# A change to a kernel

A Trainium2 kernel in raw Bass. Each change is traced through the code before it is run; then its result is given, and at the end why.

## The inputs

From the reference program:

~~~python
D_MODEL = 1024
BATCH = 1
SEQ = 256
DEPTH = 2
HEAD_DIM = 64
Q_BLOCK = 128
EPS = 1e-6
NEG = -1e30
NUM_BUCKETS = 32
MAX_DISTANCE = 128
BIAS_HEADS = 16
NSA_HEADS = 8
NSA_KV_HEADS = 2
NSA_GROUP = NSA_HEADS // NSA_KV_HEADS
CMP_BLOCK = 32
CMP_STRIDE = 16
CMP_HIDDEN = 128
SEL_BLOCK = 64
SEL_TOPN = 16
WINDOW = 512
FORCE_BONUS = 1e3
DIFF_HEADS = 4
DIFF_VDIM = 2 * HEAD_DIM
MOBA_HEADS = 16
MOBA_BLOCK = 256
MOBA_TOPK = 3
MOBA_QCHUNK = 32
D_FF = 4 * D_MODEL
NSA_Q = NSA_HEADS * HEAD_DIM
NSA_KV = NSA_KV_HEADS * HEAD_DIM
NSA_GATES = 3 * NSA_HEADS
DIFF_QK = DIFF_HEADS * 2 * HEAD_DIM
DIFF_V = DIFF_HEADS * DIFF_VDIM
D_MIX = NSA_Q + DIFF_V
EVEN_SIZES = (NSA_Q,) + (NSA_KV,) * 6 + (NSA_GATES, DIFF_QK, DIFF_QK, DIFF_V)
EVEN_PROJ = sum(EVEN_SIZES)
ODD_PROJ = 3 * MOBA_HEADS * HEAD_DIM
ODD_MIX = MOBA_HEADS * HEAD_DIM
F32 = jnp.float32
GDN_HEADS = 6
GDN_DK = 64
GDN_DV = 64
GDN_CONV = 5
GDN_CHUNK = 64
GDN_QK_W = GDN_HEADS * GDN_DK
GDN_W = GDN_HEADS * GDN_DV
def setup_inputs(seed=0):
    out = dict(first_inputs(seed))
    for name, value in second_inputs(seed + 1).items():
        if name != "x":
            out[name + "_2"] = value
    return out
def setup_inputs(seed=0):
    import zlib
    import numpy as np
    out = dict(_drawn_inputs(seed))
    spreads = {}
    factors = {'ev_cmp_pos_k': 8.0,
     'gdn_norm_g_2': 5.764,
     'mla_q_norm_g_2': 8.0,
     'mla_kv_norm_g_2': 8.0,
     'rwkv_a0_2': 3.675,
     'rwkv_ln_g_2': 6.671,
     'rwkv_ln_b_2': 7.28,
     'final_norm_g_2': 2.832}
    for name, (base, spread) in spreads.items():
        noise = np.random.default_rng([zlib.crc32(name.encode()), seed]).standard_normal(out[name].shape)
        drawn = base * np.exp(spread * noise) if base else spread * noise
        out[name] = jnp.asarray(drawn.astype(out[name].dtype))
    for name, factor in factors.items():
        out[name] = (out[name] * factor).astype(out[name].dtype)
    return out
~~~

## The kernel

This version passes the check below. Parts that the changes do not touch are left out, as marked.

~~~python
import math
from contextlib import ExitStack
import numpy as np
import concourse.bass as bass
from concourse import mybir
F32 = mybir.dt.float32
I32 = mybir.dt.int32
ALU = mybir.AluOpType
ACT = mybir.ActivationFunctionType
AX = mybir.AxisListType
ADD, SUB, MUL, MAX, MIN = ALU.add, ALU.subtract, ALU.mult, ALU.max, ALU.min
P = 128
S = 256
T = S // P
D = 1024
# ... lines 16 to 23 left out
C_ID, C_ONE, C_BLK, C_TRI = 0, 128, 256, 384
C_SI = 640
C_E, C_L = 1152, 1155
C_NE, C_NL = 1158, 1160
C_I16, C_S16 = 1164, 1196
C_MP = (1228, 1244, 1276)
C_MQ = (1340, 1404)
C_ML = (1468, 1532)
C_B16 = 1852
C_FRQ = 1980
C_ROWOK = C_FRQ + 16
C_EPS = C_ROWOK + 2
C_N = C_EPS + 4
def shape_constants():
    c = np.zeros((P, C_N), np.float32)
    j = np.arange(P)[:, None]
    i = np.arange(P)[None, :]
    c[:, C_ID:C_ID + P] = j == i
    c[:, C_ONE:C_ONE + P] = 1
    c[:, C_BLK:C_BLK + P] = (j // 64) == (i // 64)
    for d, (inc, strict) in enumerate(((j <= i, j < i), (j >= i, j > i))):
        c[:, C_TRI + d * P:C_TRI + (d + 1) * P] = inc
        c[:, C_SI + 2 * d * P:C_SI + (2 * d + 1) * P] = strict
        c[:, C_SI + (2 * d + 1) * P:C_SI + (2 * d + 2) * P] = inc
    r, k = j % 16, np.arange(16)[None, :]
    c[:, C_B16:C_B16 + P] = j // 16 == i // 16
    c[:, C_I16:C_I16 + 16] = k == r
    c[:, C_I16 + 16:C_I16 + 32] = 15 - k == r
    c[:, C_S16:C_S16 + 16] = k > r
    c[:, C_S16 + 16:C_S16 + 32] = 15 - k < r
    for n, m in enumerate((16, 32, 64)):
        early, row, k = j % (2 * m) < m, j % m, np.arange(m)[None, :]
        c[:, C_E + n:C_E + n + 1], c[:, C_L + n:C_L + n + 1] = early, ~early
        c[:, C_MP[n]:C_MP[n] + m] = np.where(early, k <= row, k >= row)
        if n < 2:
            c[:, C_NE + n:C_NE + n + 1], c[:, C_NL + n:C_NL + n + 1] = -1.0 * early, -1.0 * ~early
            own = 64 * (j // 64) + np.arange(64)[None, :]
            c[:, C_MQ[n]:C_MQ[n] + 64] = (j // m == own // m) & np.where(early, j >= own, j <= own)
            c[:, C_ML[n]:C_ML[n] + 64] = (j // (2 * m) == own // (2 * m)) & (j // m != own // m)
    c[:, C_FRQ:C_FRQ + 16] = np.float32(10000.0) ** (-np.arange(16, dtype=np.float32) / np.float32(16))
    for t in range(T):
        c[:, C_ROWOK + t] = (t * P + np.arange(P)) >= 31
# ... lines 66 to 69 left out
    rel = np.arange(384) - 128
    n = np.maximum(rel, 0)
    large = 16 + (np.log(np.maximum(n, 1).astype(np.float32) / 16) / np.float32(math.log(8.0)) * 16).astype(np.int32)
    bucket = np.where(n < 16, n, np.minimum(large, 31))
    oh = np.zeros((32, 768), np.float32)
    oh[bucket, np.arange(384)] = rel >= 0
    oh[:, 384:] = np.where(rel >= 0, 0, 8 * NEG)
# ... lines 77 to 79 left out
QT, KCVC, KST, KD = _b1, _b1 + 1024, _b1 + 1536, _b1 + 2048
# ... lines 81 to 125 left out
class Pairs:
    def __init__(self, st):
        g = st == "g"
        self.H = H = 6 if g else 4
        self.NS = 2 * H
        self.M, self.ST, self.XT = (GM, P, XTG) if g else (RM4, 512, XTR)
        self.LT, self.MH, self.LS = (GLT, GLT + 768, 64) if g else (RM4 + 4096, RM4 + 4096 + 64, 512)
        self.QT = self.XT
        self.A, self.X, self.TMP, self.VT16 = (self.XT + 256 * H + n * 64 * H for n in range(4))
# ... lines 135 to 142 stand in the diff
UU = TX + 6144
RINGS = {"short": (0, 1, 2, 3, 4, 5), "five": (0, 1, 2, 3, 4), "hold": (5,), "long": (6, 7), "unit": (0, 1, 2, 3), "fill": (4, 5)}
UNITS = ([("sel", h) for h in range(8)] + [("win", h) for h in range(8)] + [("diff0", h) for h in range(4)] + [("diff1", h) for h in range(4)],
         [("moba", h) for h in range(16)])
FILL = ({**{i: 2 if i < 10 else 3 for i in range(14)}, 14: 4, 15: 4, 16: 4, 17: 4, 21: 3, 22: 3, 23: 2, 24: 2, 25: 2},
        {**{i: 5 for i in range(6)}, 6: 2, 7: 4, 8: 4, 9: 4, 10: 4, 12: 3, 13: 2, 14: 3, 15: 2, 16: 2, 17: 2})
PIECE_AT = ({3: 0, 7: 1, 11: 2, 13: 3, 15: 4, 17: 5}, {1: 0, 3: 1, 4: 2, 6: 3, 8: 4, 10: 5})
HALF_AT = (20, 12)
def TXB(kind, n):
    return TX + 3072 * (n % 2)
def MIX(L):
    return _mix0 if L < 2 else MIXB
# ... lines 155 to 166 left out
_INS = ["x", "bias_table", "norm_mix", "norm_mlp", "norm_final", "mlp_w1", "mlp_w2", "ev_w_in", "ev_w_out",
# ... lines 168 to 171 left out
        "rwkv_k_k_2", "rwkv_k_a_2", "rwkv_r_k_2", "rwkv_ln_g_2", "rwkv_ln_b_2", "w_out_2", "final_norm_g_2"]
# ... lines 173 to 181 left out
    def up(self, name, *key, by=1):
        s = self.sem(name)
        self.value[name] += by
        assert (name,) + key not in self.table, (name, key)
        self.table[(name,) + key] = self.last = self.value[name]
        return s, by
    def at(self, name, *key):
        s = self.sem(name)
        return s, (self.known[(name,) + key] if self.known else 1)
def view(t, off, *dims, p0=0, np_=P):
    w = t.shape[1]
    return bass.AP(t, p0 * w + off, [[w, np_]] + [list(x) for x in dims])
def program(nc, a, out, known=None):
    ctx = ExitStack()
    with ctx:
        C = Counts(nc, ctx, known)
        up, at = C.up, C.at
# ... lines 199 to 201 left out
        ps = ctx.enter_context(nc.psum_tensor("banks", [P, 8 * 512], F32))
# ... lines 203 to 206 left out
        cst = sb("consts", C_N)
        cols = sb("columns", 2 * P)
        rows = sb("row_params", 2680)
# ... lines 210 to 213 left out
        R = sb("region", R_N)
# ... lines 215 to 220 left out
        R_SUB, R_GN, R_LNG, R_LNB, R_FIN, R_AL, R_DT, R_LAM = 0, 128, 256, 768, 1280, 2304, 2328, 2352
        def cc(c, n=1):
            return cst[:, c:c + n]
        IDENT = cst[:, C_ID:C_ID + P]
# ... lines 225 to 238 left out
        for L in range(4):
# ... lines 240 to 253 left out
        slot_of = {key: n % SLOTS for n, (key, _) in enumerate(plan)}
# ... lines 255 to 263 left out
        def _(sp):
# ... lines 265 to 269 left out
            for n, (key, parts) in enumerate(plan):
# ... lines 271 to 276 left out
                if n == 3:
                    sp.dma_start(cst[:, C_ONE:C_EPS], a["const_masks"][:, C_ONE:C_EPS]).then_inc(*up("constants_in", 0, by=16))
                if n >= SLOTS:
                    sp.wait_ge(*at(*freed_by.get(plan[n - SLOTS][0], ("bank_full",))))
                for i, (dst, src) in enumerate(parts):
                    dst = bass.AP(slabs, dst.offset + slot * SLAB, dst.ap)
                    sp.dma_start(dst, src).then_inc(*up(f"first_slab_half{i}_in" if n == 0 else f"slab_in_slot{slot}", *key, i, by=16))
            for t in range(T):
                for half in range(2):
                    sp.wait_ge(*at("result_ready", t, half))
                    sp.dma_start(out[0, t * P:(t + 1) * P, 512 * half:512 * half + 512], view(hn, t * D + 512 * half, (1, 512)))\
                        .then_inc(*up(f"result_stored_{t}_{half}", 0, by=16))
            for t in range(T):
                for half in range(2):
                    sp.wait_ge(*at(f"result_stored_{t}_{half}", 0))
        @block.tensor
        def _(pe):
# ... lines 294 to 301 left out
            def close(ins, key):
                ins.then_inc(*up("bank_full", *key))
                closed.append(key)
# ... lines 305 to 314 left out
            def warm(n, ring="short"):
                b = RINGS[ring][turn[ring] % len(RINGS[ring])]
                if b in held:
                    pe.wait_ge(*at(reader.get(held[b], "bank_read_by_vector"), *held[b]))
                for _ in range(n):
                    mm(view(ps, b * 512, (1, 512)), IDENT, view(cst, 0, (1, 512)), start=True, stop=True)
            def transposes(key, srcs, rd, evs=(), ring="short"):
                for e in evs:
                    pe.wait_ge(*e)
                b = open_(key, ring)
                for i, s in enumerate(srcs):
                    k, m = s.shape[0], s.shape[1]
                    ins = nc.tensor.transpose(view(ps, b + i * P, (1, k), np_=m), s, cst[0:k, C_ID:C_ID + k])
                close(ins, key)
# ... lines 329 to 345 left out
            def normed_T(L, which):
                for t in range(T):
                    if L > 0:
                        warm({2: (7, 3)}.get(L, (3, 1))[t])
# ... lines 350 to 358 left out
            def mlp(L):
# ... lines 360 to 371 left out
                def w2_product(n, p, b):
                    o, tx, h, s = slab_of("w2", L, n), TXB("w2", n), HT + 4 * n * S, HS + n * 256
                    act, st = {1: (h, S), 2: (h + 2 * S, S), 3: (h + P, S), 4: (h + 2 * S + P, S),
# ... lines 375 to 378 left out
                    for k in range(2):
                        ins = mm(view(ps, b, (1, 512)), view(R, act + k * st, (1, P)), view(w, wt + k * step_, (1, 512)),
# ... lines 381 to 407 left out
                for n in range(8):
                    slab(("w2", L, n))
                    pe.wait_ge(*at("hidden_sums_ready", L, n))
                    for p in (1, 2, 6, 5, 3, 7, 4):
                        if n == 0:
                            bs[p] = open_(("y", L, p), "long" if p < 3 else "short")
# ... lines 414 to 423 left out
            def out_proj(L):
                for t in range(T):
                    for q in range(2):
                        transposes(("mixT", L, t, q),
                                   [view(R, MIX(L) + t * D + (4 * q + i) * P, (1, P)) for i in range(4)], "v",
                                   [at("mix_ready", L, t)])
                pe.wait_ge(*at("bank_read_by_scalar", "mixT", L, T - 1, 1))
# ... lines 431 to 435 left out
            def piece(skey, key, pairs, n, width, ring):
                o = slab(skey)
                b = open_(key, ring)
# ... lines 439 to 449 left out
            def out_half(L, half, ring):
                for t in range(T):
                    for n in range(2):
                        o = slab(("out", L, n))
                        b = open_(("o", L, half, t, n), ring)
                        for k in range(4):
                            kk = 4 * half + k
                            mixed = view(R, MIX(1) + kk * S + t * P, (1, P)) if L == 1 else view(hnT, kk * S + t * P, (1, P))
                            ins = mm(view(ps, b, (1, 512)), mixed, view(slabs, o + kk * 512, (1, 512)), start=k == 0, stop=k == 3)
                            if k < 3:
                                yield
                        close(ins, ("o", L, half, t, n))
                        if half == 1 and t == 1:
                            used(("out", L, n))
                        yield
            def mix_half(L, half, ring):
                for t in range(T):
                    transposes(("mixT", L, t, half), [view(R, MIX(L) + t * D + (4 * half + i) * P, (1, P)) for i in range(4)], "v",
                               [at("mix_half_ready", L, half, t)], ring)
            def attention(L, scores, values, dense, extra):
                units = UNITS[L]
                N = len(units)
                first_half = out_half(L, 0, "fill")
                def fill(i):
                    for _ in range(FILL[L].get(i, 0)):
                        next(dense if i < HALF_AT[L] else first_half, None)
                for i in range(N + 3):
                    if i < N and i % 2 == 0:
                        b = [open_(("S", *u), "unit") for u in units[i:i + 2]]
# ... lines 479 to 482 left out
                            close(mm(view(ps, b[hf] + P, (1, S)), q(P, P), k(0, S), start=True, stop=True), ("S", *units[i + hf]))
                    extra(i)
                    if L == 1 and i == HALF_AT[L]:
                        pe.wait_ge(*at("bank_read_by_scalar", "OT", 1))
                    if L == 0 and i == HALF_AT[L]:
                        mix_half(L, 0, "unit")
                    if L == 0 and i == HALF_AT[L] + 1:
                        pe.wait_ge(*at("bank_read_by_scalar", "mixT", L, T - 1, 0))
                    fill(i)
                    if L == 1 and i >= 4 and i % 2 == 0:
                        h0 = i - 4
# ... lines 494 to 504 left out
                    if 0 <= i - 2 < N:
# ... lines 506 to 508 left out
                        b = open_(key, "unit")
# ... lines 510 to 512 left out
                    if L == 0 and i == HALF_AT[L] - 1:
                        warm(2, "unit")
# ... lines 515 to 526 left out
                            if k == t and h % per == per - 1:
                                close(ins, ("O", name, h // per, t))
                for _ in first_half:
                    pass
                if L == 0:
                    warm(4)
                    mix_half(L, 1, "short")
                    pe.wait_ge(*at("bank_read_by_scalar", "mixT", L, T - 1, 1))
                else:
                    pe.wait_ge(*at("bank_read_by_scalar", "OT", 3))
                tiles = out_half(L, 1, "short")
                for _ in range(12):
                    next(tiles)
                x_T(L, 0)
                for _ in tiles:
                    pass
            def tview(base, tile, half):
                return lambda o, n: view(R, base + tile * S + o, (1, n), p0=64 * half, np_=64)
# ... lines 545 to 588 left out
            pe.wait_ge(*at("row_params_in", "w2v"))
            mm(view(ps, b, (1, 30), np_=64), view(cmpw, 0, (1, 64)), view(R, HID, (1, 30)), start=True, stop=True)
            for g in range(2):
                ins = mm(view(ps, b + 64 + 64 * g, (1, 64), np_=15), view(R, HID + 30 + 15 * g, (1, 15)),
                         view(cmpw, 64, (1, 64)), start=True, stop=True)
            close(ins, ("cmpkv",))
            pe.wait_ge(*at("kdup_ready", 0))
            def diff_projections():
                for i in range(2):
                    yield from piece(("in", 0, 3), ("dq", i), ((256 * i, None), (256 * i + P, None)), S, 512, "fill")
                    if i == 1:
                        used(("in", 0, 3))
# ... lines 601 to 611 left out
            def scores_0(name, h):
# ... lines 613 to 617 left out
                return tview(QT, h // 2, h % 2), tview(KD if name == "sel" else KD + 512, h // 4, h % 2)
# ... lines 619 to 624 left out
            def compressed(i):
                if i in (3, 4):
                    par = i - 3
                    pe.wait_ge(*at("cmp_kv_ready", 0))
                    b = open_(("Sc", par), "unit")
                    for t in range(T):
                        for hh in range(4):
                            h = 2 * hh + par
                            ins = mm(view(ps, b + (t * 4 + hh) * 16, (1, 15)),
                                     view(R, QT + (h // 2) * S + t * P, (1, P), p0=64 * par, np_=64),
                                     view(R, KCT + (h // 4) * 15, (1, 15), p0=64 * par, np_=64), start=True, stop=True)
                    close(ins, ("Sc", par))
                if i == 8:
                    pe.wait_ge(*at("cmp_probs_ready", 0))
                    transposes(("PTc",), [view(R, PC + t * P, (1, P)) for t in range(T)], "a", ring="unit")
                if i in (9, 10):
# ... lines 641 to 643 left out
                    b = open_(("Oc", t), "unit")
# ... lines 645 to 678 left out
            def invert(tag, st, between, ring="short"):
                W = PAIRS[st]
# ... lines 681 to 690 stand in the diff
                    pe.wait_ge(*at("level_matrix_ready", tag, n))
                    pe.wait_ge(*at("early_blocks_ready", tag, n))
                    for c in range(2):
                        b = open_(("Y", tag, n, c), ring)
                        for h in range(H):
                            sy = c * H + h
# ... lines 697 to 699 left out
                        close(ins, ("Y", tag, n, c))
                    between("Z", n)
                    pe.wait_ge(*at("late_blocks_ready", tag, n))
                    for c in range(2):
                        pe.wait_ge(*at("bank_read_by_scalar", "Y", tag, n, c))
                        b = open_(("Z", tag, n, c), ring)
                        for h in range(H):
                            sy = c * H + h
                            for q in (0, 64):
                                ins = mm(view(ps, b + h * m, (1, m), p0=q, np_=64), view(R, W.QT + sy * 64, (1, 64), p0=q, np_=64),
                                         view(R, W.Yk + sy * m, (1, m), p0=q, np_=64), start=True, stop=True)
                        close(ins, ("Z", tag, n, c))
                between("VT", 2)
                for c in range(2):
                    pe.wait_ge(*at("half_blocks_ready", tag, c))
                    b = open_(("VT", tag, c), ring)
                    for h in range(H):
                        for q in (0, 64):
                            ins = mm(view(ps, b + h * 64, (1, 64), p0=q, np_=64), view(R, W.V64 + (c * H + h) * 64, (1, 64), p0=q, np_=64),
                                     cst[q:q + 64, C_ID + q:C_ID + q + 64], start=True, stop=True)
                    close(ins, ("VT", tag, c))
                between("Y", 2)
                pe.wait_ge(*at("early_blocks_ready", tag, 2))
                for c in range(2):
                    b = open_(("Y", tag, 2, c), ring)
                    for h in range(H):
                        sy = c * H + h
# ... lines 727 to 729 left out
                    close(ins, ("Y", tag, 2, c))
                between("Z", 2)
                for c in range(2):
                    pe.wait_ge(*at("cross_blocks_ready", tag, c))
                    pe.wait_ge(*at("bank_read_by_scalar", "Y", tag, 2, c))
                    b = open_(("Z", tag, 2, c), ring)
                    for h in range(H):
                        sy = c * H + h
# ... lines 738 to 740 left out
                    close(ins, ("Z", tag, 2, c))
                between("X", 2)
                pe.wait_ge(*at("zero_blocks_ready", tag, 0))
                for c in range(2):
                    pe.wait_ge(*at("bank_read_by_vector", "VT", tag, c))
                    pe.wait_ge(*at("bank_read_by_scalar", "Z", tag, 2, c))
# ... lines 747 to 776 left out
            def late_gate(L, t, ring):
                o = slab(("in", L, 0))
                b = open_(("gate", L, 0, t), ring)
# ... lines 780 to 787 left out
            for L in (2, 3):
# ... lines 789 to 807 left out
                close(mm(view(ps, b, (1, 512)), cc(C_BLK, P), view(R, RKK2, (1, 512)), start=True, stop=True), ("kkss", L))
# ... lines 809 to 814 left out
                for t in range(T):
                    for ct in range(2):
                        ins = mm(view(ps, b + t * 4 + ct * 2, (1, 2)), view(R, RPR + ct * S + t * P, (1, P)),
                                 view(cst, C_BLK, (64, 2)), start=True, stop=True)
                close(ins, ("bonus", L))
                filler = dense(L)
                def decay_group(e):
# ... lines 822 to 824 left out
                    for i in range(3):
                        for d in range(2):
                            ins = mm(view(ps, b + i * P, (1, P)), view(hn, (d * 6 + 3 * (e % 2) + i) * P, (1, P)), cc(C_TRI + d * P, P),
                                     start=d == 0, stop=d == 1)
                    close(ins, ("E", L, e))
                def fill(n):
                    for _ in range(n):
                        next(filler, None)
# ... lines 833 to 867 left out
                def fill_inverse(what, n):
                    if what == "base":
# ... lines 870 to 874 left out
                    elif (what, n) in (("Y", 0), ("Z", 0)):
                        fill(2)
                    elif what == "X":
                        for t in range(T):
                            transposes(("cT", L, t), [view(R, LOW + t * 376 + 24, (1, P)), view(R, LOW + t * 376 + 152, (1, 64)),
                                                      view(R, LOW + t * 376 + 216, (1, P))], "a", [at("latents_ready", L)])
                    elif (what, n) != ("Y", 2):
                        for _ in range(2):
                            next(first_gate, None)
                first_gate = late_gate(L, 0, "long")
                invert(("r", L), "r", fill_inverse)
                for n in range(2):
                    chunks = ((0, n), (1, 1 - n))
# ... lines 888 to 893 left out
                                     view(R, RRH + d * 256 + h * 64, (1, 64)), start=True, stop=True)
                        close(ins, ("Ur", tag, n))
                    if n == 0:
                        for _ in filler:
                            pass
                        for _ in first_gate:
                            pass
                        decay_group(0)
                    else:
                        b = open_(("cum", L))
                        for t in range(T):
                            for d in range(2):
                                mm(view(ps, b + t * 24 + d * 6, (1, 6)), cc(C_TRI + d * P, P), view(sm, GG + t * 12 + d * 6, (1, 6)),
                                   start=True, stop=True)
                            ins = mm(view(ps, b + t * 24 + 12, (1, 12)), cc(C_ONE, P), view(sm, GG + t * 12, (1, 12)), start=True, stop=True)
                            if t == 0:
                                decay_group(2)
                        close(ins, ("cum", L))
                    if n == 0:
                        for d, c in chunks:
# ... lines 914 to 936 left out
                    if n == 0:
                        rwkv_rhs(1)
                        pe.wait_ge(*at("gdn_squares_ready", L))
                        for i in range(3):
                            b = open_(("qkss", L, i))
                            close(mm(view(ps, b, (1, 512)), cc(C_BLK, P), view(R, GP + i * 512, (1, 512)), start=True, stop=True), ("qkss", L, i))
# ... lines 943 to 954 left out
                def mla_up(L=L):
# ... lines 956 to 964 left out
                    for t in range(T):
                        for w in range(2):
                            transposes(("kv", L, t, w), [view(R, GC + (3 + 3 * w + i) * S + t * P, (1, P)) for i in range(3)], "a", ring="five")
# ... lines 968 to 975 left out
                for _ in range(4):
                    next(up_steps)
                gate_steps = late_gate(L, 1, "hold")
                def mla_heads():
                    for h in range(6):
                        transposes(("qkT", L, h), [view(hn, QN + t * 672 + h * 96, (1, 96)) for t in range(T)]
                                   + [view(R, KN0 + h * 96, (1, 96)), view(hn, KN1 + h * 96, (1, 96))], "a", [at("keys_ready", L)], ring="five")
# ... lines 983 to 1005 left out
                        if k == 1 and h == 5:
                            close(ins, ("mO", L, t))
                SCORES = {("base", 11): 0, ("base", 13): 1, ("Y", 0): 2, ("Z", 1): 3, ("X", 2): 4, ("U", 0): 5}
                PROBS = {("Y", 1): (0, 1), ("VT", 2): (2,), ("U", 0): (3,), ("GS", 0): (4,), ("PU", 0): (5,)}
                VALUES = {("Z", 2): (0,), ("X", 2): (1,), ("GS", 0): (2,), ("mixR", 0): (3,), ("KS", 1): (4, 5)}
                GATES = {("base", -1): 1, ("base", 14): 2, ("Z", 0): 1, ("Y", 1): 1, ("VT", 2): 1, ("Z", 2): 1, ("X", 2): 1}
                def mla_between(what, n):
                    if what == "base" and n >= 0:
                        next(up_steps, None)
                        if n >= 9:
                            next(heads, None)
                    for h in VALUES.get((what, n), ()):
                        mla_values(h)
                    for h in PROBS.get((what, n), ()):
                        mla_transpose(h)
                    if (what, n) in SCORES:
                        mla_scores(SCORES[what, n])
                    for _ in range(GATES.get((what, n), 0)):
                        next(gate_steps, None)
# ... lines 1025 to 1038 left out
                for n in range(2):
                    chunks = ((1, 1 - n), (0, n))
                    ring = ("five", "unit")[n]
                    if n == 1:
                        for w in range(2):
                            for d, c in chunks:
                                if w == 0:
                                    pe.wait_ge(*at("bank_read_by_scalar", "GS", ("g", L, d)))
                                b = open_(("KS", L, d, w), ring)
# ... lines 1048 to 1052 left out
                    for d, c in chunks:
                        if n == 1:
                            pe.wait_ge(*at("delta_rhs_ready", L, d))
                        b = open_(("U", L, d, n), ring)
# ... lines 1057 to 1060 left out
                    if n == 0:
                        mla_between("U", 0)
                        for d, c in chunks:
                            pe.wait_ge(*at("bank_read_by_vector", "U", L, d, n))
                            b = open_(("GS", ("g", L, d)), ring)
# ... lines 1066 to 1074 left out
                    for d, c in chunks:
                        pe.wait_ge(*at("bank_read_by_vector", "U", L, d, n))
                        b = open_(("PU", L, d, n), ring)
# ... lines 1078 to 1081 left out
                    if n == 0:
                        mla_between("PU", 0)
                        transposes(("mixR", L), [view(R, MIXB + t * D + k * P, (1, P)) for k in (6, 7) for t in range(T)], "v",
                                   [at("rwkv_mix_ready", L)], ring)
                        mla_between("mixR", 0)
                def mix_part(name, t, ks, ready):
                    transposes((name, L, t), [view(R, MIXB + t * D + k * P, (1, P)) for k in ks], "v", [at(ready, L, t)], "unit")
                for t in range(T):
                    mix_part("mixM", t, (3, 4, 5), "mla_mix_ready")
                out_part(1, True, False, (6, 7))
                for t in range(T):
                    pe.wait_ge(*at("bank_read_by_scalar", "mixM", L, t))
                    out_part(t, False, False, (3, 4, 5))
                    mix_part("mixG", t, (0, 1, 2), "mix_ready")
# ... lines 1096 to 1098 left out
        def full(eng, *key):
            eng.wait_ge(*at("bank_full", *key))
# ... lines 1101 to 1105 left out
        def _(pool):
            def load(dst, src, *key, slow=False):
                pool.dma_start(dst, src, allow_slow_non_contiguous=slow).then_inc(*up(*key, by=16))
            def brow(o, src, name="row_params_in"):
# ... lines 1110 to 1112 left out
                load(view(rows, o, (1, n)), bass.AP(src.tensor, src.offset, [[0, P], [1, n]]), name, o)
# ... lines 1114 to 1116 left out
            load(view(cmpw, 0, (1, 64)), a["ev_cmp_w2_k"][0], "row_params_in", "w2k")
            load(view(cmpw, 64, (1, 64)), a["ev_cmp_w2_v"][0], "row_params_in", "w2v")
# ... lines 1119 to 1121 left out
            pool.dma_start(view(R, BT, (S, 16), (1, S)), bass.AP(scratch, 1, [[1, P], [384, 16], [1, S]]))\
# ... lines 1123 to 1126 left out
            brow(R_FIN, a["norm_final"], "late_params_in")
            brow(R_AL, a["gdn_a_log_2"], "late_params_in")
            brow(R_DT, a["gdn_dt_bias_2"], "late_params_in")
            load(bass.AP(posi, 0, [[T, P], [1, T]]), a["positions_2"].rearrange("b (t p) -> p (b t)", p=P), "late_params_in", "all", slow=True)
            pool.wait_ge(*at("vbd_cleared", 0))
            pool.wait_ge(*at("cmp_kv_ready", 0))
# ... lines 1133 to 1148 stand in the diff
                pool.wait_ge(*at("half_blocks_ready", tag, 1))
                nc.gpsimd.memset(view(R, W.XT, (P, W.NS), (1, 64), p0=64, np_=64), 0.0).then_inc(*up("zero_block_written", tag, 0))
                pool.wait_ge(*at("zero_block_written", tag, 0))
                nc.gpsimd.memset(view(R, W.XT + W.NS * P + 64, (P, W.NS), (1, 64), np_=64), 0.0).then_inc(*up("zero_blocks_ready", tag, 0))
            for L in (2, 3):
                for st in ("r", "g"):
                    if st == "g":
                        pool.wait_ge(*at("bank_read_by_vector", "G", L, 2, 1))
# ... lines 1157 to 1163 stand in the diff
                        nc.gpsimd.memset(view(hnT, GS, (1, 768)), 0.0).then_inc(*up("state_cleared", L))
        @block.scalar
        def _(act):
            def step(ins):
                s, _ = up("scalar_step", C.value.get("scalar_step", 0))
# ... lines 1169 to 1177 left out
            def rstd(o, n, scale, eps):
                v = view(sm, o, (1, n))
                step(A(v, v, ACT.Ln, scale=scale, bias=cc(C_EPS + eps)))
# ... lines 1181 to 1200 left out
            def mlp(L):
# ... lines 1202 to 1205 left out
                step(A(v, v, ACT.Ln, scale=1.0 / D, bias=cc(C_EPS)))
# ... lines 1207 to 1217 left out
            def mix_T(L):
                for t in range(T):
                    for q in range(2):
                        copy_out(view(hnT, 4 * q * S + t * P, (S, 4), (1, P)), "mixT", L, t, q, dims=((P, 4), (1, P)))
            def mix_half(L, half):
                for t in range(T):
                    copy_out(view(hnT, 4 * half * S + t * P, (S, 4), (1, P)), "mixT", L, t, half, dims=((P, 4), (1, P)))
            def softmax_exp(L, pieces, extra):
                units = UNITS[L]
                N = len(units)
                for i in range(N + 2):
# ... lines 1229 to 1243 left out
                    if L == 0 and i == HALF_AT[L]:
                        mix_half(L, 0)
                    if L == 1 and i in (6, 10, 14):
                        copy_out(view(R, MIX(1) + (i // 4 - 1) * 512, (1, 512)), "OT", i // 4 - 1)
                if L == 0:
                    mix_half(L, 1)
                else:
                    copy_out(view(R, MIX(1) + 3 * 512, (1, 512)), "OT", 3)
            CAUSAL = ((0, P, 0), (P, S, 1))
            def load(dst, src, *key, slow=False):
                act.dma_start(dst, src, allow_slow_non_contiguous=slow).then_inc(*up(*key, by=16))
            act.dma_start(cst[:, C_ID:C_ONE], a["const_masks"][:, C_ID:C_ONE]).then_inc(*up("identity_in", 0, by=16))
            def rload(r0, src, tile=0, w=P):
                load(view(R, STG + tile * P, (1, w), p0=r0, np_=src.shape[0]), src, "column_params_in", "s", tile, r0)
            def layer_weights(l):
                load(view(mlaw, 0, (1, 576)), a["mla_w_uq_2"][l, 0:P, :], "mla_weights_in", "a", l)
                load(view(mlaw, 576, (1, 576), np_=64), a["mla_w_uq_2"][l, P:192, :], "mla_weights_in", "b", l)
                load(view(mlaw, 1152, (1, 768)), a["mla_w_ukv_2"][l], "mla_weights_in", l + 2)
                load(view(rww, 0, (256, 2), (1, 256), np_=64), a["rwkv_w2_2"][l].rearrange("e d c -> d e c"), "lora_weights_in", "a", l)
                load(view(rww, 0, (256, 2), (1, 256), p0=64, np_=64), a["rwkv_a2_2"][l].rearrange("e d c -> d e c"), "lora_weights_in", l + 2)
# ... lines 1264 to 1266 left out
            for (c0, _), src in ((K_MU, a["rwkv_mu_2"].rearrange("l e (k p) -> (l e k) p", p=P)),
# ... lines 1268 to 1284 left out
            for i in range(2):
                copy_out(view(R, QT + i * 512, (1, 512)), "q", i)
# ... lines 1287 to 1341 left out
            for t in range(T):
# ... lines 1343 to 1347 left out
                step(A(l1, view(sm, SS + t, (1, 1)), ACT.Ln, scale=1.0 / D, bias=cc(C_EPS)))
                step(A(e2, l1, ACT.Exp, scale=-1.0))
                step(A(r2, view(sm, SS + 2 + t, (1, 1)), ACT.Ln, scale=e2, bias=cc(C_EPS)))
# ... lines 1351 to 1354 left out
            def matrix_halves(tag, st):
                W = PAIRS[st]
# ... lines 1357 to 1363 left out
            def invert(tag, st, between):
                W = PAIRS[st]
                H = W.H
                between("Y", 0)
                for n, m in enumerate(LEVELS):
                    for c in range(2):
                        copy_out(view(R, W.Yk + c * H * m, (1, H * m)), "Y", tag, n, c, n=H * m)
                    if n == 1:
                        act.wait_ge(*at("blocks_updated", tag, 0))
                        for k, col in ((0, C_E + 1), (1, C_L + 1)):
                            ins = A(view(R, W.V64 + 32 * k, (64, W.NS), (1, 32)), view(R, W.VX, (32, W.NS), (1, 32)), ACT.Copy, scale=cc(col))
# ... lines 1375 to 1378 left out
                    between("Z", n)
                    if n == 0:
                        between("Y", 1)
                between("VT", 2)
                for c in range(2):
                    copy_out(view(R, W.Y64 + c * H * 64, (1, H * 64)), "Y", tag, 2, c, n=H * 64)
                between("Z", 2)
                for c in range(2):
                    b = full(act, "Z", tag, 2, c)
                    step(A(view(R, W.XT + c * H * P + 64, (P, H), (1, 64), np_=64), view(ps, b, (64, H), (1, 64), np_=64), ACT.Copy, scale=-1.0))
                    say(A(view(R, W.XT + (W.NS + c * H) * P, (P, H), (1, 64), p0=64, np_=64), view(ps, b, (64, H), (1, 64), p0=64, np_=64),
                          ACT.Copy, scale=-1.0), read("scalar", "Z", tag, 2, c))
            for L in (2, 3):
                if L == 3:
                    norm(L, "mix")
                if L == 2:
                    act.wait_ge(*at("x_normed", 0))
                    load(view(rows, R_FIN, (1, D)), bass.AP(a["final_norm_g_2"].tensor, a["final_norm_g_2"].offset, [[0, P], [1, D]]),
                         "final_gain_in", 0)
                    layer_weights(0)
                def rw_out(m, k):
                    copy_out(view(R, RP + 2 * m * 258 + 1, (258, k), (1, S)), "rw", L, m, dims=((S, k), (1, S)))
                def conv_in(n, m, k):
                    copy_out(view(R, GP + (4 * n + 2 * m) * 260 + 2, (260, k), (1, S)), "gqkv", L, n, m, dims=((S, k), (1, S)))
                def gate_tanh(n, t):
# ... lines 1404 to 1425 left out
                step(A(view(R, RKK2, (1, 512)), view(ps, b, (1, 512)), ACT.Ln, bias=cc(C_EPS)))
# ... lines 1427 to 1455 left out
                for o, n in ((SS, 192), (SS + 2, 128)):
                    step(A(view(sm, o, (1, 2)), view(sm, o, (1, 2)), ACT.Ln, scale=1.0 / n, bias=cc(C_EPS)))
# ... lines 1458 to 1468 left out
                step(A(view(sm, GAB, (1, 24)), view(sm, GAB, (1, 24)), ACT.Ln, bias=cc(C_EPS + 2)))
                step(A(view(sm, GBT, (12, 2), (1, 12)), view(R, LOW + 12, (376, 2), (1, 12)), ACT.Exp, scale=-1.0))
                act.wait_ge(*at("late_params_in", "all"))
                say(A(view(sm, GAL, (1, 12)), view(rows, R_AL + 12 * (L - 2), (1, 12)), ACT.Exp), up("softplus_ready", L))
                nc.scalar.preload_act_table_set("silu_and_others")
                def inverse_between(what, n):
                    if (what, n) == ("Y", 0):
                        gate_tanh(1, 0)
                    if (what, n) == ("Y", 1):
                        gate_tanh(1, 1)
                    if (what, n) == ("VT", 2):
# ... lines 1480 to 1502 left out
                for i in range(3):
                    b = full(act, "qkss", L, i)
                    say(A(view(R, GP + i * 512, (1, 512)), view(ps, b, (1, 512)), ACT.Ln, bias=cc(C_EPS)), read("scalar", "qkss", L, i))
                step(A(view(R, GP, (1, 768)), view(R, GP, (1, 768)), ACT.Exp, scale=-0.5, bias=cc(C_EPS + 3)))
# ... lines 1507 to 1543 left out
                def mla_between(what, n):
                    if (what, n) == ("Y", 0):
                        mla_exp(0)
                    if (what, n) == ("Z", 0):
                        mla_exp(1)
                        mla_exp(2)
                    if (what, n) == ("Y", 1):
                        probs_T(0)
                        probs_T(1)
                    if (what, n) == ("Z", 1):
                        mla_exp(3)
                    if (what, n) == ("VT", 2):
                        probs_T(2)
                invert(("g", L), "g", mla_between)
                gate_tanh(0, 1)
                nc.scalar.preload_act_table_set("natural_log_exp_and_others")
                act.wait_ge(*at("rwkv_var_ready", L))
                rstd(RSS, 8, 1.0 / 64, 1)
                act.sem_inc(up("rwkv_rstd_ready", L)[0], 1)
# ... lines 1563 to 1576 left out
                def mix_part(name, t, k):
                    copy_out(view(hnT, k * S + t * P, (S, 3), (1, P)), name, L, t, dims=((P, 3), (1, P)))
                for t in range(T):
                    mix_part("mixM", t, 3)
# ... lines 1581 to 1584 left out
                for t in range(T):
                    mix_part("mixG", t, 0)
# ... lines 1587 to 1590 left out
        def _(dve):
            V = nc.vector
            def step(ins):
                s, _ = up("vector_step", C.value.get("vector_step", 0))
# ... lines 1595 to 1611 left out
            def normed_T(L, which, tiles=range(T)):
                base = {"mix": (CN_MIX, CN_MIX + 8, CN_G2, CN_G2 + 8)[L] if L < 4 else 0, "mlp": CN_MLP + 8 * L}[which]
                for t in tiles:
                    for q in range(2):
                        key = ("hnT", which, L, t, q)
                        b = full(dve, *key)
                        say(V.tensor_tensor(view(hnT, 4 * q * S + t * P, (S, 4), (1, P)), view(ps, b, (P, 4), (1, P)),
                                            view(cols, base + 4 * q, (1, 4), (0, P)), MUL), read("vector", *key))
# ... lines 1620 to 1628 left out
            def weight_sums(kind, L, n):
# ... lines 1630 to 1633 left out
                if (kind, n) == ("w2", 0):
                    dve.wait_ge(*at("bank_full", "h", L, 6, 3))
                elif (kind, n) == ("w2", 1):
                    dve.wait_ge(*at("bank_full", "h", L, 7, 3))
                elif n > 1:
                    dve.wait_ge(*(at("bank_full", "h", L, n - 2, 3) if kind == "w1" else at("w2_slab_used", L, n - 2)))
# ... lines 1640 to 1645 left out
            def angles():
                dve.wait_ge(*at("late_params_in", "all"))
                step(V.tensor_copy(view(sm, PF, (1, 2)), bass.AP(posi, 0, [[T, P], [1, T]])))
                for t in range(T):
                    for w, ph in enumerate((0.25, 0.0)):
                        v = view(sm, TRG + w * 32 + t * 16, (1, 16))
                        k_ = view(sm, TRK, (1, 16))
                        ts(v, cc(C_FRQ, 16), view(sm, PF + t, (1, 1)), None, MUL)
# ... lines 1654 to 1661 left out
            def x_gained(t):
                tt(view(hn, t * D, (1, D)), view(x, t * D, (1, D)), view(rows, R_FIN, (1, D)), MUL)
# ... lines 1664 to 1829 left out
            def softmax(L, bias_head, before, after):
                for i, (name, h) in enumerate(UNITS[L]):
                    before(i)
                    if i >= 3:
                        dve.wait_ge(*at("bank_full", "PT", *UNITS[L][i - 3]))
# ... lines 1835 to 1952 left out
            def invert(tag, st, beta, between):
                W = PAIRS[st]
                H, NS = W.H, W.NS
# ... lines 1956 to 2005 left out
                for n, m in enumerate(LEVELS):
# ... lines 2007 to 2016 left out
                    if n == 0:
                        between("late", 0)
                        dve.wait_ge(*at("bank_full", "Y", tag, 0, 1))
# ... lines 2020 to 2056 left out
            for L in (2, 3):
# ... lines 2058 to 2239 left out
                for n in range(2):
# ... lines 2241 to 2269 left out
                    if n == 0:
                        dve.wait_ge(*at("bank_full", "E", L, 1))
# ... lines 2272 to 2423 left out
            for t in range(T):
                dve.wait_ge(*at("end_rstd_ready", t))
                dve.wait_ge(*at("final_gain_in", 0))
# ... lines 2427 to 2431 left out
def kernel(**inputs):
# ... lines 2433 to 2445 left out
    _, known = build(None)
    nc, _ = build(known)
    r = _run(nc, [arrays], core_ids=[0])
    return r.results[0]["out"]
~~~

## The check

Each version is built for the chip and then run in the instruction-level simulator with its race detector on. The run must end, and the outputs must be finite and agree with the reference within bounds. A version can fail by a data race, a semaphore race, a deadlock, NaN or inf, wrong values, a read of memory that it has not written, or a refusal by the build. The simulator fills memory that was never written with NaN and refuses most reads of bytes that still belong to an earlier tile.

## Change 1, to the kernel above

~~~diff
--- before.py
+++ after.py
@@ -135,8 +135,6 @@
         self.V64, self.P64, self.Y64 = (GV64, GLT, GLT + 768) if g else (MIXB + 512 * n for n in range(3))
         self.V16 = GV16 if g else RV16
         self.VTX, self.VX, self.Pk, self.Yk = (GKD, GKD + 384, GC + 1536, GC + 1920) if g else (RKX + 256 * n for n in range(4))
-    def row(self, k):
-        return self.QT + (k % 4) * 60 * self.H
 PAIRS = {"g": Pairs("g"), "r": Pairs("r")}
 ZR = HT + 8192
 HS, TX = ZR + 1024, ZR + 7168
@@ -681,10 +679,14 @@
                 H, NS = W.H, W.NS
                 between("base", -1)
                 for k in range(15):
-                    n = 2 * NS * (15 - k)
-                    pe.wait_ge(*at("base_row_picked", tag, k))
+                    w = 15 - k
+                    if k == 0:
+                        pe.wait_ge(*at("base_ready", tag, 0))
                     b = open_(("B", tag, k), ring)
-                    close(mm(view(ps, b, (1, n)), cc(C_B16, P), view(R, W.row(k), (1, n)), start=True, stop=True), ("B", tag, k))
+                    for d, row in ((0, k), (1, 15 - k)):
+                        ins = mm(view(ps, b + d * NS * w, (1, NS * w)), view(cst, C_ID + row, (16, 8), (0, 16)),
+                                 view(R, W.A + 16 * NS * d + k + 1, (16, NS), (1, w)), start=True, stop=True)
+                    close(ins, ("B", tag, k))
                     between("base", k)
                 for n, m in enumerate(LEVELS):
                     between("Y", n)
@@ -1133,16 +1135,6 @@
             for h in range(8):
                 pool.dma_start(view(R, VBD + h * 64, (1, 64), p0=16 * h, np_=15), view(R, VCN + (h // 4) * 64, (1, 64), np_=15))\
                     .then_inc(*up("vbd_ready", 0, h, by=16))
-            def picks(tag, st):
-                W = PAIRS[st]
-                pool.wait_ge(*at("base_ready", tag, 0))
-                for k in range(15):
-                    w = 15 - k
-                    if k >= 4:
-                        pool.wait_ge(*at("bank_full", "B", tag, k - 4))
-                    nc.gpsimd.tensor_tensor(view(R, W.row(k), (w * W.NS, 2), (w, W.NS), (1, w)),
-                                            view(R, W.A + k + 1, (16 * W.NS, 2), (16, W.NS), (1, w)),
-                                            view(cst, C_I16 + k, (16, 2), (0, W.NS), (0, w)), MUL).then_inc(*up("base_row_picked", tag, k))
             def zero_blocks(tag, st):
                 W = PAIRS[st]
                 pool.wait_ge(*at("bank_full", "Z", tag, 1, 1))
@@ -1157,7 +1149,6 @@
                         W = PAIRS[st]
                         nc.gpsimd.tensor_copy(view(R, W.X, (16 * W.NS, 2), (16, W.NS), (1, 16)), view(cst, C_I16, (16, 2), (0, W.NS), (1, 16)))\
                             .then_inc(*up("unit_rows_ready", L))
-                    picks((st, L), st)
                     zero_blocks((st, L), st)
                     if st == "g":
                         pool.wait_ge(*at("bank_full", "gate", L, 0, 1))
~~~

### Trace

1. Hunks in order.
   - `Pairs.row` is removed. It named four scratch slots of 60·H columns from `QT` in `R`.
   - Tensor engine, `invert`: the wait on `base_row_picked` for each row becomes one wait on `base_ready` at k=0. One matmul (stationary `C_B16`, moving `row(k)`) becomes two, with a strided identity as stationary and `A` as moving, into the same bank.
   - Pool: `picks` is deleted, with its wait on `base_ready`, its waits on `bank_full` B, its writes to `row(k)` and its increments of `base_row_picked`.
   - Pool loop: the call `picks((st, L), st)` is deleted. `zero_blocks` now follows directly.

2. What did the old pair compute? Pool multiplied `A + k + 1` by `view(cst, C_I16 + k, (16, 2), ...)`. `c[:, C_I16:C_I16+16] = k == r` keeps partitions with p%16 = k for d=0. `15 - k == r` keeps p%16 = 15-k for d=1. `C_B16` then sums inside each group of 16, so out[p] = A[16·(p//16)+k] for d=0, and the row at 15-k for d=1.

3. What does the new stationary compute? `view(cst, C_ID + row, (16, 8), (0, 16))` is [step, count], so column 16b+c is identity column row+16b. The product lhsT.T @ rhs gives out[16b+c] = A[row+16b].
   - k=0: d=0 uses columns 0,16,...,112; d=1 has row 15 and uses 15,31,...,127.
   - k=7: rows 7 and 8, ending at 119 and 120.
   - k=14: rows 14 and 1, ending at 126 and 113.
   No column leaves `C_ID:C_ID+128`. The loop pair `((0, k), (1, 15 - k))` matches the two masks, so the selected rows are the same.

4. Moving operand and output layout, type g, NS=12.
   - k=0: w=15, each product has 180 columns, at b and b+180, total 360. The old n was 2·12·15=360.
   - k=7: w=8, 96 columns each, total 192.
   - k=14: w=1, 12 each, total 24.
   For r, NS=8, the first trip is 120+120=240. The old `row(k)` had dims (w·NS, 2), (w, NS), (1, w), so element (d,s,j) sat at d·NS·w+s·w+j. The new product streams (16,NS),(1,w) to b+d·NS·w, which gives the same place. The last read for g at k=0 is A+192+11·16+1+14=A+383, the last column of the 2·16·12=384 wide block. Everything fits one 2 KiB bank.

5. Two `start=True` in one bank: does the second spoil the first? The Trainium skill's PSUM page states that the first-matmul flag clears status bits over the bank and the written quadrants, not data. The d=0 product is complete after one matmul and nothing accumulates onto it later. The d=1 columns are disjoint. The data of both survive.

6. Does one increment cover both products? `close(ins, ("B", tag, k))` attaches to the d=1 matmul. The Trainium skill's TensorE page says that matmuls complete in program order, so `bank_full` B implies both are written. Both use the full array at one tile position, so the row-tile collision does not arise.

7. Operand legality. Both inputs are fp32 in SBUF and partitions come from dim 0 alone with the tensor's row step, as `view` builds it. The stationary has 8·16=128 columns with a zero inner step. The fast weight load excludes fp32, so its column-step limit does not bear here. The moving side is 2-D in its free part against a flat output of equal count. Would the builder demand equal shapes? The body of `mm` is left out and the Trainium skill does not say; element counts agree. This leaves a small residual, not a finding.

8. Who orders `A` before the tensor engine reads it? The deleted `picks` began with `pool.wait_ge(*at("base_ready", tag, 0))` and then read exactly these columns on all 128 partitions. The new code waits on the same key at k=0, and its later trips follow that wait on the same queue. The producer lines are left out, but the value awaited covered the identical bytes for another engine.

9. May Vector change `A` while the tensor engine still reads it? Old Pool at k=0..3 waited for nothing further, and at k=7 only for `bank_full` B 3, never for a Vector event. A Vector write to columns above k within the loop would therefore already be unordered with Pool's read. A write after the last row's `bank_full` B 14 now follows the tensor engine's last read, since that matmul signals completion. The direct read closes no later than the old product did.

10. Identity availability: `C_ID:C_ONE` is loaded under `identity_in`. Its wait in the tensor block is in lines left out, yet `transposes` and `warm` use `IDENT` and `cst[0:k, C_ID:...]` in layers 0 and 1, before any `invert`. Nothing rewrites it in the printed lines.

11. Does removing the wait per row let the tensor engine overwrite an unread bank? `b = open_(("B", tag, k), ring)` remains before both matmuls. Its body is left out, but `warm` shows the scheme: a held bank makes it wait for `bank_read_by_vector` or the mapped reader. The picks only supplied the moving operand and never said that Vector had read a bank. Banks stay guarded by `open_`.

12. Waits that leave with `picks`: could a later Pool write now come early? `zero_blocks` first waits for `bank_full` Z 1 1, issued after B 14 on the tensor queue, then for `half_blocks_ready` before its memset of `XT`. Z of level 1 is the last printed reader of `QT` before these memsets. Those waits are later than every deleted one, so Pool's next layer and `state_cleared` do not advance past them.

13. Does anything use the removed chain for the unit rows? Pool's `tensor_copy` into `W.X` increments `unit_rows_ready`. Formerly B also followed that copy through Pool. The waiter is in lines left out; the increment has its own name, which supports an explicit wait. No printed line shows Vector relying on B instead. Open only to that extent.

14. Deadlock: the tensor engine formerly waited for `base_row_picked` 0, which itself required `base_ready`. The new wait stands at the same place after `between("base", -1)`, so it needs nothing new. Pool no longer waits for rows and proceeds to the Z wait, which the tensor engine supplies. No cycle is added.

15. Values on the way: the identity product adds zeros times all 128 partitions, where `C_B16` limited the sum to 16. Pool had already multiplied every partition of these columns, so any NaN would have reached the bank before. Finite entries stay finite.

16. The weighing: row selection, column layout, bank use and signalling agree with the old path. The riskiest new access is the direct read of `A` by the tensor engine, closed by `pe.wait_ge(*at("base_ready", tag, 0))`. What remains is operand-shape acceptance in `mm` and a hidden reliance on Pool's chain, neither shown by a printed line. The forecast is a pass.

Verdict before the run: it passes the check (chance of passing: 82 in 100).

### Result

The version was refused by the build.

~~~text
AssertionError: matmul: the stationary operand (lhsT) lowers to [[2002, 128], [16, 8], [0, 16]], which must be a [K, M] pattern with exactly one free dimension (got 3 dims including the partition dim); slice or rearrange lhsT so its free dims merge (the compiler back end: "RHS AP can only have one free dimension")
  line 2436, in build: return nc, program(nc, a, out, known)
  line 290, in program: @block.tensor
  line 887, in _: invert(("r", L), "r", fill_inverse)
  line 687, in invert: ins = mm(view(ps, b + d * NS * w, (1, NS * w)), view(cst, C_ID + row, (16, 8), (0, 16)),
~~~

## Trying a fix

The message refuses the stationary operand: `[[2002, 128], [16, 8], [0, 16]]` is 128 partitions at a row step of 2002 (`C_N`), then 8 groups at step 16 and 16 repeats at step 0. A [K, M] stationary may have one free dimension, and steps 16 and 0 cannot merge. Step 7 counted 128 columns and doubted only the moving side. The change set it off with `view(cst, C_ID + row, (16, 8), (0, 16))`. One repair is to hold that selection as contiguous columns. Its matrix is block diagonal, so 64-partition halves need 64 columns per row: 16 rows take 1024, exactly `[QT, A)` for r (256·4) and within 1536 for g. Pool can write them once per inversion as `C_B16` times `C_I16`, leaving `A` read directly. The other printed matmuls have flat stationaries.

~~~diff
--- before.py
+++ after.py
@@ -683,8 +683,11 @@
                     if k == 0:
                         pe.wait_ge(*at("base_ready", tag, 0))
+                        pe.wait_ge(*at("base_select_ready", tag, 64))
                     b = open_(("B", tag, k), ring)
                     for d, row in ((0, k), (1, 15 - k)):
-                        ins = mm(view(ps, b + d * NS * w, (1, NS * w)), view(cst, C_ID + row, (16, 8), (0, 16)),
-                                 view(R, W.A + 16 * NS * d + k + 1, (16, NS), (1, w)), start=True, stop=True)
+                        for q in (0, 64):
+                            ins = mm(view(ps, b + d * NS * w, (w, NS), (1, w), p0=q, np_=64),
+                                     view(R, W.QT + 64 * row, (1, 64), p0=q, np_=64),
+                                     view(R, W.A + 16 * NS * d + k + 1, (16, NS), (1, w), p0=q, np_=64), start=True, stop=True)
                     close(ins, ("B", tag, k))
                     between("base", k)
@@ -1136,4 +1139,11 @@
                 pool.dma_start(view(R, VBD + h * 64, (1, 64), p0=16 * h, np_=15), view(R, VCN + (h // 4) * 64, (1, 64), np_=15))\
                     .then_inc(*up("vbd_ready", 0, h, by=16))
+            def base_select(tag, st):
+                W = PAIRS[st]
+                pool.wait_ge(*at("base_ready", tag, 0))
+                for q in (0, 64):
+                    nc.gpsimd.tensor_tensor(view(R, W.QT, (64, 16), (1, 64), p0=q, np_=64),
+                                            view(cst, C_I16, (1, 16), (0, 64), p0=q, np_=64),
+                                            view(cst, C_B16 + q, (0, 16), (1, 64), p0=q, np_=64), MUL).then_inc(*up("base_select_ready", tag, q))
             def zero_blocks(tag, st):
                 W = PAIRS[st]
@@ -1150,4 +1160,5 @@
                         nc.gpsimd.tensor_copy(view(R, W.X, (16 * W.NS, 2), (16, W.NS), (1, 16)), view(cst, C_I16, (16, 2), (0, W.NS), (1, 16)))\
                             .then_inc(*up("unit_rows_ready", L))
+                    base_select((st, L), st)
                     zero_blocks((st, L), st)
                     if st == "g":
~~~

Each stationary is now 64 contiguous columns on 64 partitions, the form the level products already use, so the refusal should go. The output has the moving operand's shape. Pool writes after `base_ready`, as the deleted picks did, and the tensor engine waits for both halves. The main risk is space: for r the columns 960 to 1023 past `QT` were outside the old four slots, and an unprinted user could still hold them. Later `QT` writers likely follow the last base row. Chance of passing: 77 in 100.

The patched version failed with a data race.

~~~text
RaceCondition: Serialization hazard (Pool instruction with Q7 core 4 reading SBUF partitions 64-79 then Pool instruction with Q7 core 0 reading SBUF partitions 64-79): the earlier instruction is Pool instruction #34 and engine Pool is only synchronized with Pool instructions through #33 when the current instruction issues; two Q7 cores both reading, or both writing, the same 16 SBUF partitions at the same time can corrupt data and hang the Pool engine (seen on trn2 hardware). Make the Pool engine wait for the earlier instruction's completion before it issues the current one.
Earlier instruction:
I-5452 :  PL TensorCopy wait:S[bank_read_by_vector]>=206 out=[dt.float32@region_set+17828:[[26148, 128], [1, 384]]] in=[dt.float32@consts_set+1164:[[2002, 128], [16, 2], [0, 12], [1, 16]]]  update:S[unit_rows_ready]++1
Current instruction:
[cut]
~~~

### A second try, on top of the first

The refusal of the stationary is gone and the kernel now builds; the first patch fell short in its Pool order. The earlier instruction is the `tensor_copy` that writes `W.X` and increments `unit_rows_ready`: it covers 128 partitions, so core 4 reads partitions 64 to 79 of `consts_set`. The current one is cut, but core 0 on the same partitions fits the q=64 multiply of `base_select`, whose cores count from partition 64. Pool is synchronized through #33 and the copy is #34; `base_ready` does not imply its end. The copy's own count must be awaited before `base_select`. The full-width memset that increments `state_cleared` is the same slip ahead of the next layer's q=64 multiply, unless a left-out wait orders it. Both multiplies use cores 0 to 3 on separate halves.

~~~diff
--- before.py
+++ after.py
@@ -1160,4 +1160,5 @@
                         nc.gpsimd.tensor_copy(view(R, W.X, (16 * W.NS, 2), (16, W.NS), (1, 16)), view(cst, C_I16, (16, 2), (0, W.NS), (1, 16)))\
                             .then_inc(*up("unit_rows_ready", L))
+                        pool.wait_ge(*at("unit_rows_ready", L))
                     base_select((st, L), st)
                     zero_blocks((st, L), st)
@@ -1165,4 +1166,5 @@
                         pool.wait_ge(*at("bank_full", "gate", L, 0, 1))
                         nc.gpsimd.memset(view(hnT, GS, (1, 768)), 0.0).then_inc(*up("state_cleared", L))
+                        pool.wait_ge(*at("state_cleared", L))
         @block.scalar
         def _(act):
~~~

Pool waits for the copy's increment before it issues either multiply, so core 4 has finished with partitions 64 to 79 when core 0 starts there. Each new wait is for an instruction already issued on the same queue, so no cycle arises, and no semaphore is added. The later half-width memsets wait for events behind the base rows. What remains is the 64 extra columns for r and values not yet compared, since the race stopped the run. Chance of passing: 80 in 100.

The patched version passed the check.

The run confirms that the refusal by the build and the reported race are gone and the check passes; the patched version was not run on a chip. The patch cures the fault. Pool still makes selectors once per inversion, 1024 columns of `R` at `QT` are used for them, and the tensor engine waits for Pool once. The picks for each row stay deleted. That r's last 64 columns were free, and that later writers of `QT` follow the last base row, were guesses at left-out lines, and no run tested the `state_cleared` wait alone.

## Why change 1 failed

The rule comes from the first message: a stationary operand has one free dimension. These two free dims would merge only if the outer step equalled the inner step times the inner count, and here that product is 0·16 = 0, not 16. The original `cc(C_B16, P)` was a plain run of 128 columns, and the row was picked in the moving operand.

The first patch brought a second fault. In a Pool compute instruction the Q7 cores are counted from the operand's start partition, and two cores must not both read, or both write, the same 16 partitions at the same time. The Trainium skill's GPSIMD page states that consecutive Pool instructions are not a barrier between cores. The original picks started at partition 0, as the copy into `W.X` does, so each core kept its own partitions.

On a chip. The build refuses this version, so no program exists and nothing reaches a chip.

The trace in hindsight. Step 7 went wrong. It wrote "The stationary has 8·16=128 columns with a zero inner step", checked the count and fast weight load, then spent its doubt on the moving side. Step 3 had the two pairs (16, 8) and (0, 16) written out; trying to merge them would have exposed the second free dimension. The patched version reads 64 contiguous columns per half.

Step 9 holds but for one column. Behind `bank_full` of B k, Pool's read of row k was over, since it preceded `base_row_picked` and that matmul. Pool could still be reading for rows k+1 to k+4, from column k+2 up, so a Vector write there was unordered with it. Of the columns above k, only column k+1, which no later pick reads, was safe to write at that point.

Step 15 says `C_B16` "limited the sum to 16". It had nonzero weights in 16 rows, but its product also ran over all 128 partitions, with zeros elsewhere. Its remark on NaN still holds.

To carry over. When a change gives a matmul a new stationary pattern, write out its [step, count] pairs after the partition pair and check that they merge into one. A repeated column (step 0) inside a stepped run does not, so such a selector must be stored as plain columns, or the row picked in the moving operand as the original did. When Pool compute instructions start at different partitions, as these halves do next to a full-width copy, count the Q7 cores from each start partition and wait for an earlier Pool instruction that put another core on the same partitions.
